# A change to a kernel

A Trainium2 kernel in Tile for eight cores. Each change is traced through the code before it is run; then its result is given, and at the end why.

## The inputs

From the reference program:

~~~python
D_MODEL = 1024
BATCH = 1
SEQ = 256
DEPTH = 2
HEAD_DIM = 64
ROT_DIM = HEAD_DIM // 4
ROPE_THETA = 500000.0
NORM_EPS = 1e-6
Q_BLOCK = 128
D_FF = 2816
SB_HEADS = 4
NSA_HEADS = 8
NSA_GROUPS = 2
NSA_HPG = NSA_HEADS // NSA_GROUPS
NSA_CMP_LEN = 32
NSA_CMP_STRIDE = 16
NSA_CMP_HIDDEN = 2 * HEAD_DIM
NSA_SEL_LEN = 64
NSA_SEL_N = 16
NSA_WINDOW = 512
NSA_FORCED_SCORE = 1.0e4
DSA_HEADS = 4
DSA_IDX_HEADS = 8
DSA_IDX_DIM = 32
DSA_IDX_ROT = DSA_IDX_DIM // 4
DSA_TOPK = 256
SB_W = SB_HEADS * HEAD_DIM
NSA_QW = NSA_HEADS * HEAD_DIM
NSA_KVW = NSA_GROUPS * HEAD_DIM
DSA_QW = DSA_HEADS * HEAD_DIM
IN_WIDTHS = (SB_W, SB_W, SB_W,
             NSA_QW, NSA_KVW, NSA_KVW, NSA_KVW, NSA_KVW, NSA_KVW, NSA_KVW, 3 * NSA_HEADS,
             DSA_QW, HEAD_DIM, HEAD_DIM, DSA_IDX_HEADS * DSA_IDX_DIM, DSA_IDX_DIM, DSA_IDX_HEADS)
D_IN = sum(IN_WIDTHS)
kernel_name = "hybrid_sb_nsa_dsa_macaron"
_drawn_inputs = setup_float32
def setup_float32(seed: int = 0) -> dict:
    key = jax.random.key(0)
    ks = jax.random.split(key, 21)
    f32 = jnp.float32
    def normal(k, shape, scale):
        return jax.random.normal(k, shape, f32) * scale
    def gain(k, shape):
        return 1.0 + 0.02 * jax.random.normal(k, shape, f32)
    D, L = D_MODEL, DEPTH
    cmp_in = NSA_CMP_LEN * HEAD_DIM
    return {
        "x": jax.random.normal(ks[0], (BATCH, SEQ, D), f32),
        "ffn1_norm": gain(ks[1], (L, D)),
        "ffn1_w_gu": normal(ks[2], (L, D, 2 * D_FF), D ** -0.5),
        "ffn1_w_down": normal(ks[3], (L, D_FF, D), D_FF ** -0.5),
        "mix_norm": gain(ks[4], (L, D)),
        "w_in": normal(ks[5], (L, D, D_IN), D ** -0.5),
        "w_gate": normal(ks[6], (L, D, 3 * D), D ** -0.5),
        "nsa_q_norm": gain(ks[7], (L, HEAD_DIM)),
        "nsa_k_norm": gain(ks[8], (L, 3, HEAD_DIM)),
        "nsa_cmp_pe": normal(ks[9], (L, 2, NSA_CMP_LEN, HEAD_DIM), 0.1),
        "nsa_cmp_w1": normal(ks[10], (L, 2, cmp_in, NSA_CMP_HIDDEN), cmp_in ** -0.5),
        "nsa_cmp_w2": normal(ks[11], (L, 2, NSA_CMP_HIDDEN, HEAD_DIM), NSA_CMP_HIDDEN ** -0.5),
        "dsa_q_norm": gain(ks[12], (L, HEAD_DIM)),
        "dsa_k_norm": gain(ks[13], (L, HEAD_DIM)),
        "w_br_a": normal(ks[14], (L, SB_W, D), SB_W ** -0.5),
        "w_br_b": normal(ks[15], (L, NSA_QW, D), NSA_QW ** -0.5),
        "w_br_c": normal(ks[16], (L, DSA_QW, D), DSA_QW ** -0.5),
        "w_out": normal(ks[17], (L, D, D), D ** -0.5),
        "ffn2_norm": gain(ks[18], (L, D)),
        "ffn2_w_gu": normal(ks[19], (L, D, 2 * D_FF), D ** -0.5),
        "ffn2_w_down": normal(ks[20], (L, D_FF, D), D_FF ** -0.5),
    }
def setup_float32(seed=0):
    import zlib
    import numpy as np
    out = dict(_drawn_inputs(seed))
    spreads = {}
    factors = {'ffn1_norm': 3.049,
     'nsa_q_norm': 8.0,
     'nsa_k_norm': 8.0,
     'dsa_q_norm': 8.0,
     'dsa_k_norm': 8.0,
     'ffn2_norm': 4.399}
    for name, (base, spread) in spreads.items():
        noise = np.random.default_rng([zlib.crc32(name.encode()), seed]).standard_normal(out[name].shape)
        drawn = base * np.exp(spread * noise) if base else spread * noise
        out[name] = jnp.asarray(drawn.astype(out[name].dtype))
    for name, factor in factors.items():
        out[name] = (out[name] * factor).astype(out[name].dtype)
    return out
def setup_inputs():
    return {k: jnp.asarray(v).astype(jnp.bfloat16) for k, v in setup_float32(0).items()}
~~~

## The kernel

This version passes the check below. Parts that the changes do not touch are left out, as marked.

~~~python
import contextlib
import numpy as np
import concourse.bass as bass
from concourse import mybir
F32 = mybir.dt.float32
F16 = mybir.dt.float16
BF16 = mybir.dt.bfloat16
AF = mybir.ActivationFunctionType
OP = mybir.AluOpType
AX = mybir.AxisListType
A8 = ("core_a", "core_b", "hbm")
G8 = [list(range(8))]
NL = 2
DFF = 2816
SH = DFF // 8
TS = [(0, 128), (128, 128), (256, 96)]
EPS = 1e-6
NEG = -1e30
LNEXP = "natural_log_exp_and_others"
HS = [slice(0, 128), slice(128, 256)]
SYNC = mybir.DependencyInfo(mybir.DependencyClass.Sync, mybir.DependencyReason.DATA)
def input_shard_spec():
    last = (None, None, A8)
    return {
        "ffn1_w_down": last, "ffn2_w_down": last,
        "w_br_a": last, "w_br_b": last, "w_br_c": last, "w_out": last,
    }
def dbg(name, ap):
    pass
def _rope(pos, rot):
    inv = 500000.0 ** (-np.arange(0, rot, 2, dtype=np.float64) / rot)
    ang = np.asarray(pos, np.float64)[None, :] * inv[:, None]
    return np.cos(ang), np.sin(ang)
def _gain_row(kind, l):
    return {0: l, 1: 2 + 3 * l + 1, 2: 2 + 3 * l + 2, 3: 8 + l, 4: 10 + l}.get(kind, 12)
def _consts():
# ... lines 37 to 40 left out
    def unit(kind):
        C = np.ones((64, 256)); S = np.zeros((64, 256)); R = np.zeros((64, 64))
        A = np.zeros((64, 64)); B = np.ones(64)
# ... lines 44 to 60 left out
    CS = T32[:, :, 0:1024].reshape(8, 128, 2, 2, 256)
    EB = T32[:, :, 1024:1026]
    SEL = T32[:, :, 1026:1078].reshape(8, 128, 2, 2, 13)
    F32C = T32[:, :, 1078:1222]
    T16 = np.zeros((8, 128, 914), np.float16)
    RB = T16[:, :, 0:512].reshape(8, 128, 4, 128)
    H16 = T16[:, :, 512:658]
    DM = T16[:, :, 658:914].reshape(8, 128, 2, 128)
    BM = np.zeros((8, 8, 2, 128), np.float32)
    CSv = np.zeros_like(CS); SELv = np.zeros_like(SEL); RBv = np.zeros_like(RB)
    for c in range(8):
        for ti, (k0, k1) in enumerate(((kC, kB), (kE, kF))):
            for h, kk in enumerate((k0[c], k1[c])):
                C, S, R, A, B = unit(kk)
# ... lines 75 to 88 left out
    TB = np.zeros((8, 128, 544 + 128), np.float32)
    for c in range(8):
        tg = (32 * c + np.tile(t, 4))[:, None]
# ... lines 92 to 119 left out
def kernel(tc, ins, outs):
    with tc.manual_schedule():
        _body(tc, ins, outs)
def _body(tc, ins, outs):
    nc = tc.nc
    V, S, P, T, Q = nc.vector, nc.scalar, nc.gpsimd, nc.tensor, nc.sync
    K = {k: nc.inline_tensor(v, name="cst_" + k) for k, v in _consts().items()}
    SPLIT_MIX = [2, 1]
    IDX = [True, True]
    SPLIT_F = {(0, 0): 2, (0, 1): 1, (1, 0): 1, (1, 1): 1}
    with tc.sbuf_pool(name="w", bufs=1) as wp, tc.sbuf_pool(name="a1", bufs=1) as ap1, \
# ... lines 131 to 133 left out
        def ps_s(shape, dt=F32, name="ps_s"):
            return pss.tile(shape, dt, name=name, tag="s")
        def ps_t(shape, dt=F32, name="ps_t"):
            return pst.tile(shape, dt, name=name, tag="t")
        def ps_o(shape, dt=F32, name="ps_o"):
            return pso.tile(shape, dt, name=name, tag="o")
        hist = []
        def load(out, in_, gate=None, depth=None, eng=Q):
            d = eng.dma_start(out=out, in_=in_)
            if gate is not None:
                tc.add_manual_dep(d.ins, gate.ins.name, SYNC, reason="load after gate")
            if depth is not None and len(hist) >= depth:
                tc.add_manual_dep(d.ins, hist[-depth].ins.name, SYNC, reason="few loads in flight")
            hist.append(d)
            return d
        S.preload_act_table_set(LNEXP)
        xtm = ap1.tile([128, 2, 1024], BF16, name="xtm", tag="gm")
        xsrc = ins["x"][0].rearrange("(t p) d -> p t d", p=128)
        load(xtm[:, 0], xsrc[:, 0])
        identb = ap1.tile([128, 128], BF16, name="identb")
        load(identb[:], K["identb"][:, :], eng=S)
        gl0 = ap1.tile([8, 128], BF16, name="gl0")
# ... lines 156 to 158 left out
        def load_gu(l, f, parts=(0, 1, 2, 3), **kw):
            if (l, f) not in wgu:
                wgu[l, f] = wp.tile([128, 8, 2, SH], BF16, name=f"wgu{l}{f}", tag=f"wgu{(2*l+f)%3}")
            w = wgu[l, f]
            src = ins[("ffn1_w_gu", "ffn2_w_gu")[f]][l].rearrange("(k p) n -> p k n", p=128)
            for i in parts:
                k, g = 4 * (i // 2), i % 2
                load(w[:, k:k + 4, g], src[:, k:k + 4, bass.ds(pid * SH + g * DFF, SH)], **kw)
        def load_dn(l, f, parts=(0, 1, 2), **kw):
            if (l, f) not in wdn:
                wdn[l, f] = wp.tile([128, 8, 3, 128], BF16, name=f"wdn{l}{f}", tag=f"wdn{(2*l+f)%3}")
# ... lines 170 to 172 left out
            def part(i, **kw):
                if i < 2:
                    load(w[:, 4 * i:4 * i + 4, 0:2].rearrange("p r t n -> p r (t n)"), two[:, 4 * i:4 * i + 4], **kw)
                else:
                    load(w[0:96, :, 2], src[:, 256:352].rearrange("r p n -> p r n"), **kw)
            for i in parts:
# ... lines 179 to 183 left out
        xbt = ap1.tile([128, 2, 128], BF16, name="xbt")
        load(xbt[:], xsrc[:, :, bass.ds(pidA * 128, 128)], eng=S)
        gown = ap1.tile([8, 128], BF16, name="gown")
# ... lines 187 to 189 left out
        T16 = ap1.tile([128, 914], F16, name="T16")
        TB = ap1.tile([128, 672], BF16, name="TB")
        T32 = ap1.tile([128, 1224], F32, name="T32")
        BMt = ap1.tile([128, 2, 128], F32, name="BMt")
        P.memset(BMt[:], 0.0)
        nrm = ap1.tile([16, 64], BF16, name="nrm")
# ... lines 196 to 198 left out
        DMt = T16[:, 658:914].rearrange("p (a b) -> p a b", a=2)
        ident16 = h16[:, 0:128]
        CSt = T32[:, 0:1024].rearrange("p (a b c) -> p a b c", a=2, b=2)
        EBt = T32[:, 1024:1026]
        SELt = T32[:, 1026:1078].rearrange("p (a b) -> p a b", a=4)
        f32c = T32[:, 1078:1222]
        LOM = T32[:, 1222:1223]
        VG = T32[:, 1222:1224]
# ... lines 207 to 216 left out
        def within(v, hi):
            return nc.s_assert_within(v, 0, hi, skip_runtime_bounds_check_because="a column table of the core index")
# ... lines 219 to 221 left out
        def load_win(l, parts=tuple(range(8)), **kw):
            w = wp.tile([128, 8, 3, 128], BF16, name=f"win{l}")
            src = ins["w_in"][l].rearrange("(k p) n -> p k n", p=128)
            cols = ((0, 0, 32, oC), (0, 32, 32, oC2), (0, 64, 32, oB), (0, 96, 32, oB2),
                    (1, 0, 64, oE), (1, 64, 64, oF), (2, 0, 64, oA), (2, 64, 64, oD))
            def part(i, **kw):
                t, o, n, off = cols[i]
                load(w[:, :, t, o:o + n], src[:, :, bass.ds(off, n)], **kw)
            for i in parts:
                part(i, **kw)
            win[l] = w
            return part
        def load_wgt(l, parts=(0, 1, 2), **kw):
            w = wgt.get(l)
            if w is None:
                w = wgt[l] = wp.tile([128, 8, 3, 128], BF16, name=f"wgt{l}", tag="wgt")
            src = ins["w_gate"][l].rearrange("(k p) (b n) -> p k b n", p=128, b=3)
            for b in parts:
                load(w[:, :, b], src[:, :, b, bass.ds(pid * 128, 128)], **kw)
        iown = nc.s_assert_within(pid // 2 - pid // 4 * 2, 0, 1,
                                  skip_runtime_bounds_check_because="keys or values, by the core index")
        def load_cw1(l, parts=(0, 1), **kw):
            c1 = cw1.get(l)
            if c1 is None:
                c1 = cw1[l] = wp.tile([64, 32, 128], BF16, name="cw1", tag="cw1")
            s_ = ins["nsa_cmp_w1"][l][bass.ds(iown, 1)].squeeze(0).rearrange("(l d) h -> d l h", d=64)
            for h in parts:
                load(c1[:, 16 * h:16 * h + 16], s_[:, 16 * h:16 * h + 16], **kw)
        def load_br(l, **kw):
            w = wp.tile([128, 8, 128], BF16, name=f"wbr{l}")
            for h in range(2):
                hs = slice(64 * h, 64 * h + 64)
                load(w[hs, 0:4], ins["w_br_b"][l].rearrange("(g j d) n -> g d j n", g=2, d=64)[h], **kw)
                load(w[hs, 4:6], ins["w_br_a"][l].rearrange("(g j d) n -> g d j n", g=2, d=64)[h], **kw)
                load(w[hs, 6:8], ins["w_br_c"][l].rearrange("(g j d) n -> g d j n", g=2, d=64)[h], **kw)
            wbr[l] = w
        def load_out(l, **kw):
            w = wp.tile([128, 8, 128], BF16, name=f"wout{l}")
            load(w[:], ins["w_out"][l].rearrange("(k p) n -> p k n", p=128), **kw)
            wout[l] = w
# ... lines 262 to 267 left out
        cw2 = ap1.tile([128, 2, 64], BF16, name="cw2")
        peT = ap1.tile([32, 2, 64], BF16, name="peT")
# ... lines 270 to 275 left out
        epst = ap1.tile([128, 1], F32, name="epst")
        V.memset(epst[:], EPS)
        onet = ap1.tile([128, 1], F32, name="onet")
        V.memset(onet[:], 1.0)
        oneb = ap1.tile([128, 1], BF16, name="oneb")
        V.memset(oneb[:], 1.0)
        onesf = ap1.tile([128, 128], F32, name="onesf")
        V.memset(onesf[:], 1.0 / 1024.0)
        ssr2 = []
        for i in range(2):
            t_ = ap1.tile([128, 256], F32, name=f"ssr{i}")
            P.memset(t_[:], 0.0)
            ssr2.append(t_)
        QE = ap1.tile([128, 8, 32], F16, name="QE")
        QL = ap1.tile([128, 8, 32], F16, name="QL")
        QF = ap1.tile([128, 8, 32], F16, name="QF")
        QD = ap1.tile([128, 8, 32], F16, name="QD")
        QDl = ap1.tile([128, 8, 32], F16, name="QDl")
        for q_ in (QE, QL, QF, QD, QDl):
            P.memset(q_[:], 0.0)
        s16 = ap1.tile([128, 16], F16, name="s16")
        P.memset(s16[:], 0.0)
        vcz = ap1.tile([128, 2, 64], F16, name="vcz")
        P.memset(vcz[:], 0.0)
        pcat = ap1.tile([128, 128], F16, name="pcat")
        P.memset(pcat[:], 0.0)
        cbuf = ap1.tile([128, 257], F32, name="cbuf")
        P.memset(cbuf[:], 0.0)
        zb = ap1.tile([128, 256], BF16, name="zb")
        V.memset(zb[:], 0.0)
        def warm(n):
            if n:
                p_ = ps_t([128, 256])
                for _ in range(n):
                    T.matmul(p_[:], zb[:, 0:128], zb[:], start=True, stop=True)
        warm(14)
        g0 = ap1.tile([128, 8], F32, name="g0")
        pg = ps_t([128, 8])
        T.matmul(pg[:], gl0[:], identb[0:8, 0:8], start=True, stop=True)
        V.tensor_copy(g0[:], pg[:])
        hx = [ap2.tile([128, 8, 256], F16, name="hx0", tag="gx"), ap1.tile([128, 8, 256], F16, name="hx1", tag="VT")]
        sqj = ap1.tile([128, 1024], BF16, name="sqj", tag="gO")
        ssx = ap1.tile([128, 2], F32, name="ssx")
        dgx = ap1.tile([128, 2, 128], F32, name="dgx", tag="dgx")
        xTt = ap1.tile([128, 2, 8, 128], BF16, name="xT", tag="KV")
        xT = [xTt[:, t] for t in range(2)]
        def squares_x(t):
            S.activation(sqj[:], xtm[:, t], AF.Square, accum_out=ssx[:, t:t + 1])
            V.tensor_scalar(dgx[:, t], identb[:], ssx[:, t:t + 1], None, OP.mult)
        def flip(t):
            px = [ps_s([128, 4, 128], BF16), ps_t([128, 4, 128], BF16)]
            for k in range(8):
                T.transpose(px[k // 4][:, k % 4], xtm[:, t, k * 128:k * 128 + 128], identb[:])
            S.copy(xT[t][:, 0:4], px[0][:])
            V.tensor_copy(xT[t][:, 4:8], px[1][:])
        def prep(t, ks=range(8)):
            for k in ks:
                S.activation(hx[0][:, k, HS[t]], xT[t][:, k], AF.Copy, scale=g0[:, k:k + 1])
                V.scalar_tensor_tensor(
                    hx[1][:, k, HS[t]], xT[t][:, k], g0[:, k:k + 1], hx[0][:, k, HS[t]], OP.mult, OP.subtract)
# ... lines 336 to 339 left out
        def pm_first(h):
            pm = ps_t([128, 128])
            T.matmul(pm[:], onesf[:], dgx[:, h], start=True, stop=True)
            return pm
        def rstd_half(rstd, pm, h):
            lnm = ap2.tile([128, 128], F32, name="lnh", tag="lnh")
            S.activation(lnm[:], pm[:], AF.Ln, bias=epst[:, 0:1])
            S.activation(rstd[:, HS[h]], lnm[:], AF.Exp, scale=-0.5)
        def make_rstd(pm):
            rstd = ap2.tile([128, 256], F32, name="rstd", tag="rstd")
            lnm = ap1.tile([128, 256], F32, name="lnm", tag="lnm")
            S.activation(lnm[:], pm[:], AF.Ln, bias=epst[:, 0:1])
            S.activation(rstd[:], lnm[:], AF.Exp, scale=-0.5)
            return rstd
        state = dict(xo=None, n=0)
        go = ap1.tile([128, 6], F32, name="go")
        goh = ap1.tile([128, 6], F32, name="goh")
        gcol = ap1.tile([128, 4], F32, name="gcol")
        kn0 = ap1.tile([64, 2, 64], F32, name="kn0")
        def setup_own():
            pg = ps_t([128, 6])
            T.matmul(pg[:], gown[0:6, :], identb[0:6, 0:6], start=True, stop=True)
            V.tensor_copy(go[:], pg[:])
            V.tensor_scalar(goh[:], go[:], 0.5, None, OP.mult)
            pxo = ps_t([128, 256], BF16)
            for t in range(2):
                T.transpose(pxo[:, t * 128:t * 128 + 128], xbt[:, t], identb[:])
            xo = ap2.tile([128, 256], F32, name="xo", tag="xo")
            V.tensor_copy(xo[:], pxo[:])
            state["xo"] = xo
            state["xog"] = ap1.tile([128, 256], F32, name="xog")
            for h in range(2):
                pre_gain(2, h, xo)
        def pre_gain(gi, h, x):
            P.tensor_scalar(state["xog"][:, HS[h]], x[:, HS[h]], go[:, gi:gi + 1], None, OP.mult)
        def setup_norms():
            pn_ = ps_t([128, 16])
            for h in range(2):
                T.matmul(pn_[64 * h:64 * h + 64, 0:13], nrm[0:13, :], identb[0:13, 0:13], start=True, stop=True)
            nT = ap1.tile([128, 13], F32, name="nT")
            V.tensor_copy(nT[:], pn_[:, 0:13])
            G = ap1.tile([128, 4, 13], F32, name="G")
            V.tensor_tensor(G[:], SELt, nT[:].unsqueeze(1).to_broadcast([128, 4, 13]), OP.mult)
            V.reduce_sum(gcol[:], G[:], AX.X)
            pk_ = ps_t([64, 2, 64])
            for l in range(2):
                T.matmul(pk_[:, l], TB[0:13, 544 + 64 * l:608 + 64 * l], nrm[0:13, :], start=True, stop=True)
            V.tensor_copy(kn0[:], pk_[:])
        def make_Cg(l):
            Cg = ap1.tile([128, 2, 256], F32, name="Cg", tag="Cg")
            for t in range(2):
                P.tensor_scalar(Cg[:, t], CSt[:, 0, t], gcol[:, 2 * l + t:2 * l + t + 1], None, OP.mult)
            return Cg
        pets = {}
        def make_pet(l):
            pet = ap2.tile([64, 32], BF16, name="pet", tag="pet")
            pp = ps_t([64, 32], BF16)
            T.transpose(pp[:], peT[:, l], identb[0:32, 0:32])
            V.tensor_copy(pet[:], pp[:])
            pets[l] = pet
# ... lines 400 to 415 left out
        def lead_in(l, f, gx, get_pm, now):
            rstd = ap2.tile([128, 256], F32, name="rstd", tag="rstd")
            def scale():
                rstd_half(rstd, get_pm(0), 0)
            if now:
                scale()
            return gate_up(l, f, 0, 0, gx, 1, None if now else scale), rstd
        def ffn(cc, sems, hid, l, f, gx, ns, get_pm, lead, hooks=None):
            hooks = hooks or {}
            hown = ap2.tile([128, 3, 256], F16, name="hown", tag="hown")
# ... lines 426 to 430 left out
            if not scaled:
                rstd = ap2.tile([128, 256], F32, name="rstd", tag="rstd")
            pieces = [(h, t) for h in range(2) for t in range(3)]
            live = {}
            def s1(i):
# ... lines 436 to 442 left out
                gs = ap2.tile([128, 128], F32, name="gs", tag="gs")
                V.tensor_tensor(gs[0:n], pgu[0][0:n], rstd[0:n, HS[h]], OP.mult)
                V.tensor_scalar(gs[0:n], gs[0:n], -40.0, None, OP.max)
                sil = ap2.tile([128, 128], F32, name="sil", tag="sil")
                S.activation(sil[0:n], gs[0:n], AF.Exp, scale=-1.0)
                us = ap2.tile([128, 128], F32, name="us", tag="us")
# ... lines 449 to 453 left out
            def s2(i):
                n, sil, us = live[i]
                S.activation(sil[0:n], sil[0:n], AF.Ln, bias=onet[0:n, 0:1])
                if i == 1:
                    lnb = ap2.tile([128, 128], F32, name="lnh", tag="lnh")
                    S.activation(lnb[:], live.pop("pm")[:], AF.Ln, bias=epst[:, 0:1])
                S.activation(sil[0:n], sil[0:n], AF.Exp, scale=-1.0)
                if i == 1:
                    S.activation(rstd[:, HS[1]], lnb[:], AF.Exp, scale=-0.5)
            def s3(i):
                h, t = pieces[i]
                n, sil, us = live.pop(i)
                return V.tensor_tensor(hown[0:n, t, HS[h]], sil[0:n], us[0:n], OP.mult)
# ... lines 467 to 493 left out
            def down(h, t):
                n = TS[t][1]
                for r in range(8):
                    T.matmul(pd[h][:], wd[0:n, r, t], hid[0:n, t, r, HS[h]], start=(t == 0 and r == 0),
                             stop=(t == 2 and r == 7))
            for t in range(3):
                down(0, t)
            def rest():
                down(1, 0)
                down(1, 1)
            return pd, rest, lambda: down(1, 2)
        def gather_x(scale, gi, ns, gnext):
            g = (goh if scale == 0.5 else go)[:, gi:gi + 1]
            own = ap2.tile([128, 2, 256], F16, name="own", tag="own")
            gx = [(ap2, ap1)[s].tile([128, 8, 256], F16, name=f"gx{s}", tag=("gx", "gxl")[s]) for s in range(ns)]
# ... lines 509 to 511 left out
            sq = ap1.tile([128, 256], BF16, name="sq", tag="sqx")
            sso = ap1.tile([1, 256], F32, name="sso", tag="sso")
            def half(cc, sems, h, pd, fill=None, loads=None, early=None, idle=0, late=False):
                hs = HS[h]
                sem0, sem1 = next(sems), next(sems)
                if h == 0:
                    prev.append(state["xo"])
                    state["xo"] = ap2.tile([128, 256], F32, name="xn", tag="xo")
# ... lines 520 to 549 left out
            def get_pm(h):
                pm = ps_t([128, 128])
                T.matmul(pm[:], onesf[0:8], ssr[0:8, HS[h]], start=True, stop=True)
                return pm
            return gx, ssr, get_pm, half, outs_
        def project(l, t, s, h, gx, ns, pz):
            if t < 2:
                if s == 0:
                    pz[t, h] = (ps_o, ps_s)[t]([128, 128])
                dst = pz[t, h][:]
            else:
                if s == 0 and h == 0:
                    pz[t] = ps_s([128, 256])
                dst = pz[t][:, HS[h]]
            for k in range(8):
                T.matmul(dst, win[l][:, k, t], gx[s][:, k, HS[h]], start=(k == 0 and s == 0),
                         stop=(k == 7 and s == ns - 1))
        def mixer(l, gx, ns, ssr, get_pm, Cg, pz, load_kv, load_at, load_cm, after_a, after_o, load_gm):
            KV = ap1.tile([128, 8, 256], F16, name="KV", tag="KV")
            VT = ap1.tile([64, 8, 256], F16, name="VT", tag="VT")
            own = ap2.tile([128, 3, 256], F16, name="ownkv", tag="ownkv")
            olo = ap1.tile([128, 2, 256], F16, name="olo", tag="olo")
            def squares(t, h):
                z = pz[t, h]
                sq = ap2.tile([128, 128], BF16, name="sqz", tag="sqz")
                S.activation(sq[:], z[:], AF.Square)
                zg = ap2.tile([128, 128], F16, name="zg", tag="zg")
                S.activation(zg[:], z[:], AF.Copy, scale=gcol[:, 2 * l + t:2 * l + t + 1])
                return sq, zg
            def rotate(t, h, sq, zg):
                pa = ps_t([128, 128])
                T.matmul(pa[:], RBt[:, 2 + t], sq[:], start=True, stop=False)
                T.matmul(pa[:], BMt[:, t], ssr[:, HS[h]], start=False, stop=True)
                pr = (ps_o, ps_t)[t]([128, 128])
                T.matmul(pr[:], RBt[:, t], zg[:], start=True, stop=True)
                return pa, pr
            cmpg = ap1.tile([128, 64], F32, name="cmpg", tag="cmpg")
# ... lines 587 to 591 left out
            rstd = ap2.tile([128, 256], F32, name="rstd", tag="rstd")
            def a2a(dst, src, sem):
                return send(dst, src, remote_sem=cc.sems[sem], rearrange="R p (S t) -> S p R t",
                            sizes=dict(t=32))
            def turned(t, h, sq, zg):
                hs = HS[h]
                pa, pr = rotate(t, h, sq, zg)
                la = ap1.tile([128, 128], F32, name="la", tag="la")
                rs = ap2.tile([128, 128], F32, name="rs", tag="rs")
                S.activation(la[:], pa[:], AF.Ln, bias=EBt[:, t:t + 1])
                S.activation(rs[:], la[:], AF.Exp, scale=-0.5)
                v = ap2.tile([128, 128], F32, name="vz", tag="vz")
# ... lines 604 to 607 left out
                t32 = ap1.tile([128, 128], F32, name="t32h", tag="t32h")
# ... lines 609 to 645 left out
            cb = ap2.tile([128, 1], F32, name="cb", tag="cb")
            hz = ap1.tile([128, 15], F32, name="hz", tag="hz")
            he = ap1.tile([128, 15], F32, name="he", tag="he")
            cown = ap2.tile([16, 64], F32, name="cown", tag="cown")
            def own_mlp():
                for j in range(32):
                    T.matmul(ph[:, 15:16], cw1[l][:, j], pets[l][:, j:j + 1], start=(j == 0), stop=(j == 31))
                for j in range(32):
                    T.matmul(ph[:, 0:15], cw1[l][:, j], own[0:64, 0, j:j + 225:16], start=(j == 0), stop=(j == 31))
            def own_hz():
                V.tensor_copy(cb[:], ph[:, 15:16])
                V.tensor_scalar(hz[:], ph[:, 0:15], cb[:, 0:1], -80.0, OP.add, OP.max)
            def own_out():
                V.tensor_tensor(s16[:, 0:15], he[:], hz[:], OP.mult)
                pc = ps_t([16, 64])
                T.matmul(pc[:], s16[:], cw2[:, l], start=True, stop=True)
                return pc
            def own_send(pc):
                c = S.copy(cown[:], pc[:])
                i6 = send(cmpg[:], cown[:], remote_sem=cc.sems[6], repeat="R p f -> S (R p) f")
                load_cm(c)
                cc.wait_inc(cc.sems[6], i6, acquire=[cmpg[:]])
                blk.close()
# ... lines 669 to 675 left out
            if IDX[l]:
                t32c = ap1.tile([128, 256], F32, name="t32c", tag="t32")
# ... lines 678 to 683 left out
            load_at(m)
            cc.wait_inc(cc.sems[1], i1, acquire=[QE[0:64]] + ([QL[0:64]] if IDX[l] else []))
            pq = [ps_s([128, 2, 128]), ps_t([128, 2, 128])]
            qe = QE[:, 4:8].rearrange("p r t -> p (r t)")
# ... lines 688 to 693 left out
            QI = ap1.tile([128, 4, 128], F16, name="QI", tag="QI")
# ... lines 695 to 697 left out
            cc.wait_inc(cc.sems[2], i2, acquire=[QF[64:128]])
            cc.wait_inc(cc.sems[4], i4, acquire=[QD[64:128]] + ([QDl[64:128]] if IDX[l] else []))
            cc.wait_inc(cc.sems[3], i3, acquire=[VT[:]])
            iwl = ap1.tile([128, 2, 4, 32], F16, name="iwl", tag="iwl")
# ... lines 702 to 705 left out
            sgl = ap1.tile([128, 32], F32, name="sgl", tag="sgl")
# ... lines 707 to 713 left out
            iw = ap1.tile([128, 2], F32, name="iw", tag="iw")
            V.tensor_copy(iw[:], pw[:])
            selw = ap1.tile([128, 2, 128], F32, name="selw", tag="selw")
            V.tensor_scalar(selw[:, 0], selT, iw[:, 0:1], None, OP.mult)
            rl = ap1.tile([128, 2, 256], F32, name="rl", tag="rl")
# ... lines 719 to 731 left out
            sc = [ap1.tile([128, 256], F32, name=f"sc{i}", tag=f"sc{i}") for i in range(2)]
            tk = dict(cur=psc, r=0)
            def topk(*fns):
                r = tk["r"]
                m8 = ap2.tile([128, 8], F32, name="m8", tag="m8")
                V.max(m8[:], tk["cur"][:])
                if fns:
                    fns[0]()
                V.match_replace(sc[r % 2][:], m8[:], tk["cur"][:], -3e38)
                for f in fns[1:]:
                    f()
                tk["cur"] = sc[r % 2]
                tk["r"] = r + 1
            qg = (QE[:, 0:4].rearrange("p r t -> p (r t)"), QF[:, 0:4].rearrange("p r t -> p (r t)"))
            def scores(g):
                psg = ps_s([128, 2, 256])
                for b in range(2):
                    T.matmul(psg[:, b], qg[g], KV[:, 4 + b], start=True, stop=False)
                    T.matmul(psg[:, b], identb[:], causal, start=False, stop=True)
                return psg
            S.activation(sgl[:], sgl[:], AF.Exp, scale=-1.0)
            S.activation(sgl[:], sgl[:], AF.Ln, bias=onet[:, 0:1])
            S.activation(sgl[:], sgl[:], AF.Exp, scale=-1.0)
            gl = ap1.tile([128, 4, 32], F16, name="gl", tag="gl")
            P.tensor_tensor(gl[:], sgl[:].unsqueeze(1).to_broadcast([128, 4, 32]),
                            h16[:, 128:132].unsqueeze(2).to_broadcast([128, 4, 32]), OP.mult)
            na = ap1.tile([128, 256], F32, name="na", tag="na")
            S.activation(na[:], pz_[:], AF.Abs)
            S.activation(na[:], na[:], AF.Exp, scale=-0.125)
            S.activation(na[:], na[:], AF.Ln, bias=onet[:, 0:1])
            rp = ap1.tile([128, 256], F32, name="rp", tag="rp")
            V.tensor_scalar(rp[:], pz_[:], 0.0, 0.125, OP.max, OP.mult)
            pc_ = own_out()
            own_send(pc_)
            psg = [scores(0), scores(1)]
            pgt = ps_t([128, 6])
            T.matmul(pgt[:], gl[:], h16[:, 136:142], start=True, stop=True)
            kss = ap1.tile([32, 1], F32, name="kss", tag="kss")
            ksq = ap1.tile([32, 64], F32, name="ksq", tag="ksq")
            S.activation(ksq[:], cmpg[0:32], AF.Square, accum_out=kss[:])
            for g in range(2):
                S.activation(vcz[32:64, g], cmpg[32:64], AF.Copy, scale=VG[32:64, g:g + 1])
            S.activation(kss[:], kss[:], AF.Ln, scale=1.0 / 64, bias=epst[0:32, 0:1])
            S.activation(kss[:], kss[:], AF.Exp, scale=-0.5)
            kcn = ap1.tile([32, 64], F32, name="kcn", tag="kcn")
            S.activation(kcn[:], cmpg[0:32], AF.Copy, scale=kss[:, 0:1])
            P.tensor_tensor(kcn[:], kcn[:], kn0[0:32, l], OP.mult)
            kr = ap1.tile([32, 4, 8], F32, name="kr", tag="kr")
# ... lines 780 to 784 left out
            kc16 = ap1.tile([32, 64], F16, name="kc16", tag="kc16")
# ... lines 786 to 788 left out
            gA = ap1.tile([128, 8, 6, 32], F16, name="gA", tag="gO")
            gC = ap1.tile([128, 8, 2, 32], F16, name="gC", tag="gC")
            hblk = contextlib.ExitStack()
            cc = hblk.enter_context(tc.collective(replica_groups=G8, shared_outs=[gA[:], gC[:]], sems=2))
            Vt = ap1.tile([128, 2, 9, 64], F16, name="Vt", tag="Vt")
            def turn_v(t):
                pv = ps_t([128, 9, 64], F16)
                ts_ = slice(t * 128, t * 128 + 128)
                for u in range(8):
                    T.transpose(pv[:, u], VT[:, u, ts_], ident16[0:64, 0:64])
                T.transpose(pv[:, 8], KV[0:64, 6, ts_], ident16[0:64, 0:64])
                return pv
            pvs = [turn_v(0)]
            sg = ap1.tile([128, 3, 256], F32, name="sg", tag="sg")
            pg = [ps_s([128, 2, 256])] * 2
            def gates(b):
                if b == 2:
                    pg.append(ps_s([128, 256]))
                p_ = pg[b][:, b] if b < 2 else pg[2][:]
                for k in range(8):
                    T.matmul(p_, wgt[l][:, k, b], gx[0][:, k], start=(k == 0), stop=(k == 7))
            pvs.append(turn_v(1))
            nct = ap1.tile([128, 1], F32, name="nct", tag="nct")
            gate = ap1.tile([128, 6], F32, name="gate", tag="gate")
            wsb = ap1.tile([128, 256], F16, name="wsb", tag="wsb")
# ... lines 814 to 816 left out
            topk(lambda: V.tensor_copy(gate[:], pgt[:]))
            S.copy(Vt[:, 0], pvs[0][:])
            S.activation(wsb[:], rp[:], AF.Exp, bias=nct[:, 0:1])
            gates(0)
            gates(1)
            nm_, den_, pn_ = [], [], []
            for g in range(2):
                nm_.append(ap2.tile([128, 2], F32, name="nm", tag="nm"))
                den_.append(ap2.tile([128, 2], F32, name="den", tag="den"))
                pn_.append(ap2.tile([128, 2, 256], F16, name="pn", tag="pn"))
            def soft_max(g):
                V.reduce_max(nm_[g][:], psg[g][:], AX.X)
            def soft_neg(g):
                V.tensor_scalar(nm_[g][:], nm_[g][:], -0.125, None, OP.mult)
            def soft_exp(g):
                for b in range(2):
                    S.activation(pn_[g][:, b], psg[g][:, b], AF.Exp, scale=0.125, bias=nm_[g][:, b:b + 1],
                                 accum_out=den_[g][:, b:b + 1])
            def turn(src, diag):
                pt = ps_t([128, 2, 128])
                for t in range(2):
                    T.matmul(pt[:, t], src[:, t * 128:t * 128 + 128], diag, start=True, stop=True)
                return pt
            def kept(pt, eng):
                dst = ap2.tile([128, 2, 128], F16, name="pT", tag="pT")
                eng(dst[:], pt[:])
                return dst
            OA = ap2.tile([128, 6, 32], F16, name="OA", tag="OA")
            OC = ap2.tile([128, 2, 32], F16, name="OC", tag="OC")
            def branch(b):
                V.tensor_tensor(sg[:, b], pg[b][:, b] if b < 2 else pg[2][:], rstd[:], OP.mult)
            def floor(b):
                P.tensor_scalar(sg[:, b], sg[:, b], -40.0, None, OP.max)
            dg_ = []
            def diag(g):
                rc = ap2.tile([128, 2], F32, name="rc", tag="rc")
                V.reciprocal(rc[:], den_[g][:])
                dg = ap2.tile([128, 2, 128], F16, name="dg", tag="dg")
                for b in range(2):
                    P.tensor_scalar(dg[:, b], ident16, rc[:, b:b + 1], gate[:, 3 * g + 1 + b:3 * g + 2 + b], OP.mult, OP.mult)
                dg_.append(dg)
            topk(lambda: soft_max(0), lambda: soft_neg(0))
            S.copy(Vt[:, 1], pvs[1][:])
            soft_exp(0)
            pt_w = turn(wsb, ident16)
            warm(8)
            pk = ps_t([128, 32])
            for h in range(2):
                T.matmul(pk[64 * h:64 * h + 64], kc16[:], ident16[0:32, 0:32], start=True, stop=True)
            kcT = ap1.tile([128, 32], F16, name="kcT", tag="kcT")
            S.copy(kcT[:], pk[:])
            pcs = ps_o([128, 2, 15])
            for g in range(2):
                T.matmul(pcs[:, g], qg[g], kcT[:, 16 * g:16 * g + 15], start=True, stop=False)
# ... lines 871 to 873 left out
            soft_exp(1)
            po = ps_o([128, 2, 32])
            for h in range(4):
                for t in range(2):
                    T.matmul(po[64 * (h // 2):64 * (h // 2) + 64, h % 2], Vt[:, t, h],
                             wT[:, t, 32 * h:32 * h + 32], start=(t == 0), stop=(t == 1))
            topk(lambda: diag(0), lambda: branch(0))
            floor(0)
            S.copy(OA[:, 4:6], po[:])
            pt0 = [turn(pn_[0][:, b], dg_[0][:, b]) for b in range(2)]
            pts0 = [kept(p_, S.copy) for p_ in pt0]
            gates(2)
            nmc = ap2.tile([128, 2], F32, name="nmc", tag="nmc")
            pe_ = ap2.tile([128, 2, 15], F32, name="pec", tag="pec")
            denc = ap2.tile([128, 2], F32, name="denc", tag="denc")
            def comp_max():
                V.reduce_max(nmc[:], pcs[:], AX.X)
                V.tensor_scalar(nmc[:], nmc[:], -1e20, -0.125, OP.max, OP.mult)
            topk(lambda: diag(1), comp_max)
            branch(1)
            for g in range(2):
                S.activation(pe_[:, g], pcs[:, g], AF.Exp, scale=0.125, bias=nmc[:, g:g + 1], accum_out=denc[:, g:g + 1])
            pon = ps_o([128, 128])
            def values(g, pts):
                hs = slice(64 * g, 64 * g + 64)
                for b in range(2):
                    for t in range(2):
                        T.matmul(pon[hs], Vt[:, t, 4 + 2 * b + g], pts[b][:, t], start=(b == 0 and t == 0), stop=False)
            values(0, pts0)
            pt1 = [turn(pn_[1][:, b], dg_[1][:, b]) for b in range(2)]
            psd = ps_s([128, 256])
            T.matmul(psd[:], QF[:, 4:8].rearrange("p r t -> p (r t)"), KV[:, 6], start=True, stop=False)
            T.matmul(psd[:], identb[:], causal, start=False, stop=True)
            pts1 = [kept(p_, S.copy) for p_ in pt1]
            def comp():
                V.tensor_scalar(denc[:], denc[:], 1e-20, None, OP.max)
                V.reciprocal(denc[:], denc[:])
            topk(comp)
            for g in range(2):
                P.tensor_scalar(pcat[:, 32 + 16 * g:47 + 16 * g], pe_[:, g], denc[:, g:g + 1], gate[:, 3 * g:3 * g + 1],
                                OP.mult, OP.mult)
            floor(1)
            values(1, pts1)
            pct = ps_t([128, 128], F16)
            T.transpose(pct[:], pcat[:], ident16)
            pcT = ap1.tile([128, 128], F16, name="pcT", tag="pcT")
            S.copy(pcT[:], pct[:])
            for g in range(2):
# ... lines 922 to 926 left out
            S.activation(sg[:, 0:2], sg[:, 0:2], AF.Exp, scale=-1.0)
            warm(6)
            dm = ap1.tile([128, 256], F32, name="dm", tag="dm")
            V.tensor_scalar(dm[:], tk["cur"][:], -2e38, NEG, OP.is_gt, OP.mult)
            sd = ap1.tile([128, 256], F32, name="sd", tag="sd")
            nm = ap2.tile([128, 1], F32, name="nmd", tag="nmd")
            V.tensor_tensor_reduce(out=sd[:], in0=psd[:], in1=dm[:], op0=OP.add, op1=OP.min, scale=-0.125,
                                   scalar=3e38, accum_out=nm[:])
            branch(2)
            den = ap2.tile([128, 1], F32, name="dend", tag="dend")
            pnd = ap2.tile([128, 256], F16, name="pnd", tag="pnd")
            S.activation(pnd[:], sd[:], AF.Exp, scale=-1.0, bias=nm[:, 0:1], accum_out=den[:])
            V.reciprocal(den[:], den[:])
            dgd = ap2.tile([128, 128], F16, name="dgd", tag="dgd")
            V.tensor_scalar(dgd[:], ident16, den[:, 0:1], None, OP.mult)
            ptd = turn(pnd, dgd[:])
            warm(2)
            pT = kept(ptd, V.tensor_copy)
            S.activation(sg[:, 0:2], sg[:, 0:2], AF.Ln, bias=onet[:, 0:1])
            S.activation(sg[:, 0:2], sg[:, 0:2], AF.Exp, scale=-1.0)
            ia = cc.remote_dma_broadcast_einops(gA[:], OA[:], remote_sem=cc.sems[0], repeat="R p u t -> S p R u t")
            floor(2)
            S.activation(sg[:, 2], sg[:, 2], AF.Exp, scale=-1.0)
            S.activation(sg[:, 2], sg[:, 2], AF.Ln, bias=onet[:, 0:1])
            S.activation(sg[:, 2], sg[:, 2], AF.Exp, scale=-1.0)
            pod = ps_o([128, 64])
            for h in range(2):
                for t in range(2):
                    T.matmul(pod[64 * h:64 * h + 64], Vt[:, t, 8], pT[:, t, 64 * h:64 * h + 64], start=(t == 0), stop=(t == 1))
            ocp = V.tensor_copy(OC[:].rearrange("p j t -> p (j t)"), pod[:])
            ic = cc.remote_dma_broadcast_einops(gC[:], OC[:], remote_sem=cc.sems[1], repeat="R p u t -> S p R u t")
            after_o(ocp)
            cc.wait_inc(cc.sems[0], ia, acquire=[gA[:]])
            mg = []
# ... lines 961 to 965 left out
            m0 = ap1.tile([128, 256], F32, name="m0", tag="m0")
            def gated(b, h):
                dst = m0 if b == 0 else mg[b]
                V.tensor_tensor(dst[:, HS[h]], mg[b][:, HS[h]], sg[:, b, HS[h]], OP.mult)
            def plus(h):
                V.tensor_tensor(m0[:, HS[h]], mg[1][:, HS[h]], m0[:, HS[h]], OP.add)
# ... lines 972 to 977 left out
            hblk.close()
            pb = ps_o([128, 256])
            for u in range(2):
                T.matmul(pb[:], wbr[l][:, 6 + u], gC[:, :, u], start=(u == 0), stop=(u == 1))
            warm(18)
            mo = ap2.tile([128, 256], F16, name="mo", tag="mo")
            gm = ap1.tile([128, 8, 256], F16, name="gm", tag="gm")
            gx2, ssr_, get_pm2, half, outs_ = gather_x(1.0, 4 + l, 1, 1 if l == 0 else None)
            with tc.collective(replica_groups=G8, shared_outs=[gm[:]] + outs_, sems=6) as cc:
                sems = iter(cc.sems)
                for h in range(2):
                    hs = HS[h]
                    sem = next(sems)
                    V.tensor_tensor(pb[:, hs], pb[:, hs], sg[:, 2, hs], OP.mult)
                    if h == 0:
                        plus(1)
# ... lines 994 to 996 left out
                load_gm(m)
                pd = [ps_o([128, 128]), ps_o([128, 128])]
                def w_out(h):
                    for k in range(8):
                        T.matmul(pd[h][:], wout[l][:, k], gm[:, k, HS[h]], start=(k == 0), stop=(k == 7))
                w_out(0)
                half(cc, sems, 0, pd[0], lambda: w_out(1), idle=4)
                lead = half(cc, sems, 1, pd[1], lambda: lead_in(l, 1, gx2, get_pm2, False), x2 if l == 0 else None,
                            None, 4, True)
            return gx2, get_pm2, lead
        Cgs = {}
        def mix_setup():
            setup_norms()
            make_pet(0)
            make_pet(1)
            Cgs[0] = make_Cg(0)
        def in0a(g):
            load_cw1(0, parts=(0,), gate=g)
        def in0b(g):
            load_cw1(0, parts=(1,), gate=g)
        def kv0(g):
            load_wgt(0, parts=(0,), gate=g)
        def at0(g):
            load_wgt(0, parts=(1, 2), gate=g)
            load_br(0, gate=g)
        def cm0(g):
            load_out(0, gate=g)
            load_gu(0, 1, gate=g)
            load_cw1(1, gate=g)
            late.append(load_win(1, parts=(0, 1, 2, 3), gate=g))
        late = []
        def ao0(g):
            load_dn(0, 1, parts=(0,), gate=g)
            late[0](6, gate=g)
            load_gu(1, 0, parts=(1,), gate=g)
        def gm0(g):
            load_dn(0, 1, parts=(1,), gate=g)
        def x2(g):
            load_dn(0, 1, parts=(2,), gate=g)
            load_gu(1, 0, parts=(0, 2, 3), gate=g)
        def f1a(g):
            load_dn(1, 0, parts=(0,), gate=g)
        def f1(g):
            load_dn(1, 0, parts=(1,), gate=g)
        def h1(*parts):
            def go_(g):
                for i in parts:
                    late[0](i, gate=g)
            return go_
        def q1(g):
            load_dn(1, 0, parts=(2,), gate=g)
# ... lines 1048 to 1050 left out
        def in1b(g):
            pass
        def kv1(g):
            load_wgt(1, parts=(0,), gate=g)
        def at1(g):
            load_wgt(1, parts=(1, 2), gate=g)
            load_br(1, gate=g)
        def cm1(g):
            load_out(1, gate=g)
            load_gu(1, 1, gate=g)
            load_dn(1, 1, gate=g)
        def skip(g):
            pass
        def hidden():
            return ap1.tile([128, 3, 8, 256], F16, name="hid", tag="hid")
# ... lines 1066 to 1081 left out
                def fill():
                    for t in range(3):
                        project(l, t, 0, 0, gxn, ns, pz)
# ... lines 1085 to 1097 left out
        xb = ap1.tile([128, 256], BF16, name="xb")
        sent_ = ap1.tile([1, 8], F32, name="sent")
        xt = ap1.tile([128, 2, 128], BF16, name="xt")
        fo = ap1.tile([128, 2, 8, 128], BF16, name="fo", tag="KV")
# ... lines 1102 to 1117 left out
        for h in range(2):
            d = Q.dma_start(out=outs[0][0, h * 128:h * 128 + 128].rearrange("p (r d) -> p r d", d=128), in_=fo[:, h])
            if h == 0:
                tc.add_manual_dep(d.ins, sent.ins.name, SYNC, reason="the last exchange goes first")
~~~

## The check

Each version is built for the chip and then run in the instruction-level simulator with its race detector on. The run must end, and the outputs must be finite and agree with the reference within bounds. A version can fail by a data race, a semaphore race, a deadlock, NaN or inf, wrong values, a read of memory that it has not written, or a refusal by the build. The simulator fills memory that was never written with NaN and refuses most reads of bytes that still belong to an earlier tile. Tile gives a tile its slot at its first write; tiles of one tag take their slots in the order in which the code first writes them, while other ready work may be reordered; a deadlock over slots is found when the kernel is built.

## Change 1, to the kernel above

~~~diff
--- before.py
+++ after.py
@@ -277,6 +277,8 @@
         V.memset(epst[:], EPS)
         onet = ap1.tile([128, 1], F32, name="onet")
         V.memset(onet[:], 1.0)
+        ones16 = ap1.tile([128, 64], F16, name="ones16")
+        V.memset(ones16[:], 1.0)
         oneb = ap1.tile([128, 1], BF16, name="oneb")
         V.memset(oneb[:], 1.0)
         onesf = ap1.tile([128, 128], F32, name="onesf")
@@ -844,7 +846,7 @@
             OA = ap2.tile([128, 6, 32], F16, name="OA", tag="OA")
             OC = ap2.tile([128, 2, 32], F16, name="OC", tag="OC")
             def branch(b):
-                V.tensor_tensor(sg[:, b], pg[b][:, b] if b < 2 else pg[2][:], rstd[:], OP.mult)
+                (P if b < 2 else V).tensor_tensor(sg[:, b], pg[b][:, b] if b < 2 else pg[2][:], rstd[:], OP.mult)
             def floor(b):
                 P.tensor_scalar(sg[:, b], sg[:, b], -40.0, None, OP.max)
             dg_ = []
@@ -913,6 +915,7 @@
                 P.tensor_scalar(pcat[:, 32 + 16 * g:47 + 16 * g], pe_[:, g], denc[:, g:g + 1], gate[:, 3 * g:3 * g + 1],
                                 OP.mult, OP.mult)
             floor(1)
+            S.activation(sg[:, 0], sg[:, 0], AF.Exp, scale=-1.0)
             values(1, pts1)
             pct = ps_t([128, 128], F16)
             T.transpose(pct[:], pcat[:], ident16)
@@ -924,8 +927,7 @@
             if l == 0:
                 after_a(oa_)
             topk()
-            S.activation(sg[:, 0:2], sg[:, 0:2], AF.Exp, scale=-1.0)
-            warm(6)
+            warm(8)
             dm = ap1.tile([128, 256], F32, name="dm", tag="dm")
             V.tensor_scalar(dm[:], tk["cur"][:], -2e38, NEG, OP.is_gt, OP.mult)
             sd = ap1.tile([128, 256], F32, name="sd", tag="sd")
@@ -933,27 +935,26 @@
             V.tensor_tensor_reduce(out=sd[:], in0=psd[:], in1=dm[:], op0=OP.add, op1=OP.min, scale=-0.125,
                                    scalar=3e38, accum_out=nm[:])
             branch(2)
-            den = ap2.tile([128, 1], F32, name="dend", tag="dend")
+            V.tensor_scalar(sg[:, 2], sg[:, 2], -40.0, None, OP.max)
             pnd = ap2.tile([128, 256], F16, name="pnd", tag="pnd")
-            S.activation(pnd[:], sd[:], AF.Exp, scale=-1.0, bias=nm[:, 0:1], accum_out=den[:])
-            V.reciprocal(den[:], den[:])
-            dgd = ap2.tile([128, 128], F16, name="dgd", tag="dgd")
-            V.tensor_scalar(dgd[:], ident16, den[:, 0:1], None, OP.mult)
-            ptd = turn(pnd, dgd[:])
-            warm(2)
+            S.activation(pnd[:], sd[:], AF.Exp, scale=-1.0, bias=nm[:, 0:1])
+            ptd = turn(pnd, ident16)
+            warm(4)
             pT = kept(ptd, V.tensor_copy)
-            S.activation(sg[:, 0:2], sg[:, 0:2], AF.Ln, bias=onet[:, 0:1])
-            S.activation(sg[:, 0:2], sg[:, 0:2], AF.Exp, scale=-1.0)
+            S.activation(sg[:, 1:3], sg[:, 1:3], AF.Exp, scale=-1.0)
+            S.activation(sg[:], sg[:], AF.Ln, bias=onet[:, 0:1])
+            S.activation(sg[:], sg[:], AF.Exp, scale=-1.0)
             ia = cc.remote_dma_broadcast_einops(gA[:], OA[:], remote_sem=cc.sems[0], repeat="R p u t -> S p R u t")
-            floor(2)
-            S.activation(sg[:, 2], sg[:, 2], AF.Exp, scale=-1.0)
-            S.activation(sg[:, 2], sg[:, 2], AF.Ln, bias=onet[:, 0:1])
-            S.activation(sg[:, 2], sg[:, 2], AF.Exp, scale=-1.0)
-            pod = ps_o([128, 64])
+            pod = ps_o([128, 2, 64])
             for h in range(2):
                 for t in range(2):
-                    T.matmul(pod[64 * h:64 * h + 64], Vt[:, t, 8], pT[:, t, 64 * h:64 * h + 64], start=(t == 0), stop=(t == 1))
-            ocp = V.tensor_copy(OC[:].rearrange("p j t -> p (j t)"), pod[:])
+                    T.matmul(pod[64 * h:64 * h + 64, 1], ones16[:], pT[:, t, 64 * h:64 * h + 64], start=(t == 0), stop=(t == 1))
+            rden = ap1.tile([128, 64], F32, name="rden", tag="rden")
+            V.reciprocal(rden[:], pod[:, 1])
+            for h in range(2):
+                for t in range(2):
+                    T.matmul(pod[64 * h:64 * h + 64, 0], Vt[:, t, 8], pT[:, t, 64 * h:64 * h + 64], start=(t == 0), stop=(t == 1))
+            ocp = V.tensor_tensor(OC[:].rearrange("p j t -> p (j t)"), pod[:, 0], rden[:], OP.mult)
             ic = cc.remote_dma_broadcast_einops(gC[:], OC[:], remote_sem=cc.sems[1], repeat="R p u t -> S p R u t")
             after_o(ocp)
             cc.wait_inc(cc.sems[0], ia, acquire=[gA[:]])
~~~

### Trace

1. The diff, in order.
- Hunk 1: a new SBUF tile `ones16`, [128, 64] F16, 128 bytes per partition, set to 1.0 by `V.memset`.
- Hunk 2: `branch(b)` moves from VectorE to GpSimd for b = 0 and 1. Its operands are `sg[:, b]`, `pg[b][:, b]` and `rstd`.
- Hunk 3: the Exp on `sg[:, 0]` moves up, to just after `floor(1)`.
- Hunk 4: the joint Exp on `sg[:, 0:2]` goes, and `warm(6)` becomes `warm(8)`.
- Hunk 5: the floor of `sg[:, 2]` moves to VectorE. `den`, `dgd` and their tags go. The transpose of `pnd` uses `ident16`. The sigmoid tail is joined over `sg[:]`. `pod` grows to [128, 2, 64], with a `ones16` matmul for the denominator and a new tile `rden`. `OC` becomes a product.

2. Hunk 1. Who writes `ones16` before its first read? `V.memset(ones16[:], 1.0)` covers all 128 partitions and 64 columns in the setup, under the same name. The only reader is `T.matmul(pod[64 * h:64 * h + 64, 1], ones16[:], ...)`, far later. No tag is shared, so no slot is reused. The growth is 128 bytes, plus 256 for `rden`, less `dend` and `dgd` (`dgd` alone is 256 bytes per slot). No space sum is needed.

3. Hunk 2, operands by trip.
- b = 0: the instruction becomes `P.tensor_tensor(sg[:, 0], pg[0][:, 0], rstd[:], OP.mult)`.
- b = 1: `P.tensor_tensor(sg[:, 1], pg[1][:, 1], rstd[:], OP.mult)`.
- b = 2: still VectorE, reading `pg[2][:]`.

Where does `pg[b]` live? Inside `mixer`, `pg = [ps_s([128, 2, 256])] * 2`, so entries 0 and 1 are one tile from `pss`. This `pg` hides the setup's smaller `pg`, since `mixer` is its own function. `gates(b)` writes that tile with `T.matmul(p_, wgt[l][:, k, b], gx[0][:, k], ...)`.

The pool's declaration is in the left-out lines 131 to 133. The memory is still settled by the writer: the Trainium skill's PSUM page says that TensorE's only output path is PSUM. So `pg[0]` and `pg[1]` are PSUM tiles, 2 x 256 x 4 = 2048 bytes, one bank.

4. Is a PSUM input legal for the engine now chosen? `P` is bound by `V, S, P, T, Q = nc.vector, nc.scalar, nc.gpsimd, nc.tensor, nc.sync`, so it is GpSimd. The same page states that GpSimd has no PSUM read or write port, and that any GpSimd operation with a PSUM operand fails the back end's verifier. The second input, `pg[b][:, b]`, is such an operand.

Could the instruction be routed elsewhere? The engine is explicit: `(P if b < 2 else V)` gives `nc.gpsimd`, not `nc.any`. Nothing in the line copies the tile to SBUF first.

Is the call reached? `topk(lambda: diag(0), lambda: branch(0))` calls its second function through `for f in fns[1:]`, and `branch(1)` is called directly. Both sit in the straight path of `mixer`. No condition guards them, so the instruction is always emitted.

5. Do other GpSimd instructions printed here take PSUM tiles? `pre_gain` reads `x`, which is the SBUF tile `xo`. `make_Cg` reads `CSt` and `gcol`. `floor` reads `sg`. `diag` reads `ident16`, `rc` and `gate`, and `gate` is first copied out of `pgt` by `V.tensor_copy(gate[:], pgt[:])`. The `pcat` step reads `pe_`, `denc` and `gate`, all SBUF. None of these gives a counterexample to step 4; each PSUM value is evacuated by VectorE or ScalarE before GpSimd sees it.

6. Hunks 3 and 4. Does each column of `sg` get exactly one floor and one first Exp?
- Column 0: `branch(0)`, `floor(0)`, then the new Exp after `floor(1)`.
- Column 1: `branch(1)`, `floor(1)`, then Exp inside `sg[:, 1:3]`.
- Column 2: `branch(2)`, `V.tensor_scalar(sg[:, 2], sg[:, 2], -40.0, None, OP.max)`, then Exp inside `sg[:, 1:3]`.

Then Ln with bias 1 and Exp with scale -1 run once over all of `sg[:]`. All three get 1/(1 + exp(-x)). Tile tracks these reads and writes across engines, so no wait is lost. `warm(8)` only adds two matmuls to its own scratch tile.

7. Hunk 5, the denominator. `pnd` holds exp(nm - sd), with its largest entry 1, in F16. `turn(pnd, ident16)` yields [keys, t, queries], unnormalised. The ones matmul contracts 128 keys for t = 0 and 1, and puts the sum for each of 64 queries on every one of 64 output partitions.
- h = 0 writes partitions 0 to 63 of `pod[:, 1]`.
- h = 1 writes partitions 64 to 127.

The value matmul places head dimension on partitions and the same 64 queries on columns, in `pod[:, 0]`. Multiplying by `rden` therefore divides each query by its own sum. The sum includes an entry near 1, so the reciprocal is finite.

8. Do the two groups in `pod` disturb each other? The tile takes 2 x 64 x 4 = 512 bytes, within one bank. The `ones16` groups finish both t trips before the value groups begin. A later `start=True` clears only the written-bits over the bank and quadrants, not the data, as the Trainium skill's PSUM page says. Nothing accumulates onto column block 1 afterwards.

The bank conflict between `V.reciprocal(rden[:], pod[:, 1])` and the value matmuls is a different-engine pair within one tensor, which Tile's bank tracking orders. `V.tensor_tensor` for `OC` has one PSUM input, `pod[:, 0]`, and `rden` from SBUF, which meets the limit of one PSUM tensor input.

9. Removed names. `den` and `dgd` were used only in the replaced block: the new Exp has no `accum_out`, and `turn` takes `ident16`. No remaining printed line reads them. `ocp` still names the write of `OC`, so `after_o(ocp)` keeps its gate.

10. Weighing. The arithmetic, the order and the new PSUM layout of hunk 5 close. The certain fault is in hunk 2: two unconditional GpSimd instructions per layer read a PSUM tile. It is met while building, before any race or value can be observed, and on every schedule. The forecast is a refusal by the build over the PSUM operand of `branch(0)`.

Verdict before the run: the build refuses it (chance of passing: 2 in 100).

### Result

The version was refused by the build.

~~~text
ValueError: I-1244 (InstTensorTensor): ins[0], tensor 'ps_s_1138', is in PSUM, which the Pool engine (nc.gpsimd) cannot read or write, and the compiler refuses it. Issue this instruction on nc.vector or nc.scalar, or give it a tensor in SBUF
~~~

## Why change 1 failed

Another version passed the same check. Against the failing version (the hunks that bear on the fault; 2 others are left out):

~~~diff
--- before.py
+++ after.py
@@ -846,7 +846,7 @@
             OA = ap2.tile([128, 6, 32], F16, name="OA", tag="OA")
             OC = ap2.tile([128, 2, 32], F16, name="OC", tag="OC")
             def branch(b):
-                (P if b < 2 else V).tensor_tensor(sg[:, b], pg[b][:, b] if b < 2 else pg[2][:], rstd[:], OP.mult)
+                V.tensor_tensor(sg[:, b], pg[b][:, b] if b < 2 else pg[2][:], rstd[:], OP.mult)
             def floor(b):
                 P.tensor_scalar(sg[:, b], sg[:, b], -40.0, None, OP.max)
             dg_ = []
~~~

The rule comes from the message and from the Trainium skill's PSUM page: the Pool engine can neither read nor write PSUM, and the compiler refuses such an instruction.

The line at fault is `(P if b < 2 else V).tensor_tensor(sg[:, b], pg[b][:, b] if b < 2 else pg[2][:], rstd[:], OP.mult)`. `P` is `nc.gpsimd`, named outright, so nothing picks another engine. In `mixer`, `pg = [ps_s([128, 2, 256])] * 2` makes entries 0 and 1 one tile from `ps_s`, and the matmuls of `gates(b)` fill it, which places it in PSUM.

`topk(lambda: diag(0), lambda: branch(0))` calls `branch(0)` unconditionally, and the instruction's first input is then `pg[0][:, 0]`. The message names `InstTensorTensor`, `ins[0]` and tensor `ps_s_1138`, which fits. The first such instruction is likely the one from `branch(0)`; `branch(1)` reads the same tile on the same engine and would be refused as well.

The hunk shown of the repair puts `V.tensor_tensor` back for every b. VectorE may read PSUM, and only one of the two inputs, `pg`, lies there, since `rstd` is an SBUF tile. This cures the fault rather than hiding it.

On a chip. The build refuses this version, so no program exists and nothing reaches a chip.

The trace in hindsight. The forecast was right. Step 4 decided it, with step 3 showing that `pg[0]` and `pg[1]` lie in PSUM.

One detail of step 4 is false: it calls `pg[b][:, b]` the second input. It is the second operand after the output `sg[:, b]`, but the first input, the `ins[0]` of the message; `rstd` is the second. The conclusion does not depend on it. 

Step 3 infers the memory from its writer because the pool's declaration is left out; the message confirms it with "is in PSUM". Its 2 x 256 x 4 = 2048 bytes holds.

The result settles only hunk 2. Steps 6 to 8, on the sigmoid order and the `pod` layout, were not run in this version. No second fault was named.

To carry over. When an elementwise instruction is moved to `nc.gpsimd`, trace each operand to the pool that made it or the engine that fills it; one tensor filled by matmul and not yet copied to SBUF is enough for refusal.
